# A change to a kernel

A Trainium2 kernel in raw Bass. Each change is traced through the code before it is run; then its result is given, and at the end why.

## The inputs

From the reference program:

~~~python
D_MODEL = 1024
BATCH = 1
SEQ = 128
DEPTH = 2
DEC_BATCH = 1
DEC_SEQ = 512
PAST_LEN = 128
GRID_W = 64
EPS = 1e-6
ROPE_THETA = 10000.0
QBLOCK = 128
NEG_INF = -1e30
NA_HEADS = 6
NA_DH = 64
NA_WIN_R = 8
NA_WIN_C = 16
NA_QB = NA_WIN_C
NA_KB = 2 * NA_WIN_C
NA_WIDTH = NA_HEADS * NA_DH
POOL_WINDOWS = (2, 4, 8, 16)
POOL_G = 64
POOL_WIDTH = POOL_G * len(POOL_WINDOWS)
MLA_HEADS = 6
MLA_NOPE = 64
MLA_ROPE = 32
MLA_QK = MLA_NOPE + MLA_ROPE
MLA_V = 64
MLA_Q_RANK = 256
MLA_KV_RANK = 128
MLA_WIDTH = MLA_HEADS * MLA_V
MIX_WIDTH = NA_WIDTH + POOL_WIDTH + MLA_WIDTH
IN_SPLITS = (NA_WIDTH, NA_WIDTH, NA_WIDTH, POOL_WIDTH, MLA_Q_RANK, MLA_KV_RANK, MLA_ROPE)
IN_WIDTH = sum(IN_SPLITS)
PEER_HEADS = 8
PEER_NKEYS = 128
PEER_NEXP = PEER_NKEYS * PEER_NKEYS
PEER_DKEY = 128
PEER_TOPK = 16
PEER_TOK_BLOCK = 128
kernel_name = 'hybrid_flow_backbone_step'
~~~

The reference program's inputs, by name, type and shape:

~~~text
x_prompt: float32 [1, 128, 1024]
x_sample: float32 [1, 512, 1024]
c: float32 [1, 1024]
cache_nat_k: float32 [1, 2, 128, 6, 64]
cache_nat_v: float32 [1, 2, 128, 6, 64]
cache_mla_ckv: float32 [1, 2, 128, 128]
cache_mla_krope: float32 [1, 2, 128, 32]
c_ctx: float32 [1024]
w_mod: float32 [2, 1024, 6144]
b_mod: float32 [2, 6144]
norm1: float32 [2, 1024]
norm2: float32 [2, 1024]
w_in: float32 [2, 1024, 1824]
na_q_norm: float32 [2, 64]
na_k_norm: float32 [2, 64]
na_rel_bias: float32 [2, 6, 15, 31]
pool_w: float32 [2, 4, 64, 64]
pool_scale: float32 [2, 256]
mla_cq_norm: float32 [2, 256]
mla_ckv_norm: float32 [2, 128]
mla_w_uq: float32 [2, 256, 6, 96]
mla_w_ukv: float32 [2, 128, 6, 128]
mla_q_norm: float32 [2, 96]
mla_k_norm: float32 [2, 96]
w_out: float32 [2, 1024, 1024]
peer_wq: float32 [2, 1024, 1024]
peer_subkeys: float32 [2, 2, 128, 64]
peer_u: float32 [2, 16384, 1024]
peer_v: float32 [2, 16384, 1024]
~~~

## The kernel

This version passes the check below. Parts that the changes do not touch are left out, as marked.

~~~python
import itertools
import numpy as np
import concourse.bass as bass
from concourse import mybir
from contextlib import ExitStack
P = 128
D = 1024
KC = D // P
LAYERS = 2
NB = 5
CTX = NB
NKB = NB + 1
GRID_W, ROWS, STRIP = 64, 8, 16
EPS = 1e-6
HEADS = 6
# ... lines 16 to 22 left out
PH, NKEYS, TOPK = 8, 128, 16
NEXP = NKEYS * NKEYS
# ... lines 25 to 31 left out
CHUNK = {f"m{i}": ("mod", 512 * i, 512) for i in range(12)}
CHUNK.update(A=("in", 0, WIDTH), B=("in", WIDTH, WIDTH), C=("in", 2 * WIDTH, WIDTH),
             D=("in", 3 * WIDTH, POOL_W + QR), E=("in", 3 * WIDTH + POOL_W + QR, KVR + ROPE),
# ... lines 35 to 38 left out
GROUP = ((0,), (1, 2, 3, 4))
TAILS = ((0,), (1,), (2,), (3, 4))
UNITS = LAYERS * NB * PH
# ... lines 42 to 53 stand in the diff
    if b == 0:
        return [0]
    if kind == "mla":
# ... lines 57 to 71 left out
class Steps:
    def __init__(self, sem, steps):
        self.sem, self.no = sem, {step: i + 1 for i, step in enumerate(steps)}
    def at(self, step):
        return self.no[step]
    def done(self, step):
        return self.sem, self.no[step]
class Slots:
    def __init__(self, full, turns):
        self.full, self.n = full, len(full)
        self.turns, self.no = turns, {key: i for i, key in enumerate(turns)}
    def slot(self, key):
        return self.no[key] % self.n
    def before(self, key):
# ... lines 86 to 89 left out
    def filled(self, key):
        return self.fills(key), self.no[key] // self.n + 1
class Banks:
    def __init__(self, full, free):
        self.full, self.free, self.n = full, free, len(full)
        self.at, self.turn, self.prior = {}, {}, {}
# ... lines 96 to 104 left out
        self.at[key], self.turn[key] = best, self.count[lead]
        self.prior[key] = [p for p in dict.fromkeys(self.latest[i] for i in best) if p is not None]
# ... lines 107 to 110 left out
    def before(self, key):
# ... lines 112 to 116 left out
    def filled(self, key):
        return self.full[self.lead(key)], self.turn[key]
# ... lines 119 to 164 left out
def heads_of(l, blocks):
    n, last = len(blocks), blocks[-1] == GROUP[1][-1]
# ... lines 167 to 223 left out
def blend(main, other):
    out, j = [], 0
    for i, step in enumerate(main):
        out += [step]
        while j < len(other) and (j + 1) * len(main) <= (i + 1) * len(other):
            out += [other[j]]
            j += 1
    return out + other[j:]
# ... lines 232 to 242 stand in the diff
    for step in row_steps(first, end):
        out += [step]
        if step[0] != "row" or step[1] % TOPK == TOPK - 1:
            continue
        share = total * (step[1] - first + 1) / n
        while i < len(mixer) and done + cost(mixer[i]) / 2 <= share:
            done += cost(mixer[i])
            out += [mixer[i]]
            i += 1
    return out + mixer[i:]
def prompt_attention(l):
# ... lines 254 to 265 left out
def whole_order():
    square, turn = norm1(0, GROUP[0])
    end = tail(0, 0)
# ... lines 269 to 343 left out
def build(nc, x_prompt, x_sample, c, c_ctx, cache_nat_k, cache_nat_v, cache_mla_ckv, cache_mla_krope,
# ... lines 345 to 347 left out
    f32, u32, i32 = mybir.dt.float32, mybir.dt.uint32, mybir.dt.int32
    ALU, ACT, AX = mybir.AluOpType, mybir.ActivationFunctionType, mybir.AxisListType
    with ExitStack() as ctx:
        def sb(name, free, dt=f32, parts=P):
            return ctx.enter_context(nc.sbuf_tensor(name, [parts, free], dt))
        sems = {}
        def sem(name):
            if name not in sems:
                sems[name] = ctx.enter_context(nc.semaphore(name))
            return sems[name]
# ... lines 358 to 360 left out
        HO = sb("h_or_mixed", NB * D)
        NA = sb("na_qkv", 5376)
        ML = sb("mla_qkv_or_x_and_queries", 8832)
        RI = sb("expert_rows", (U_RING + V_RING) * D)
        PQ = sb("first_queries", PH * P)
        WR = sb("weight_ring", SLOTS * KC * 512)
        SC = sb("scratch", 3776)
        GB = sb("bias_or_small_weights", 2304)
        TK = sb("topk", 1283)
# ... lines 370 to 376 stand in the diff
        poolw = sb("pool_weights", POOL_W)
        ckc = sb("cached_na_k", WIDTH)
# ... lines 379 to 392 left out
        nmax = sb("neg_max", 2)
        rsum = sb("row_sums", 2 * HEADS)
# ... lines 395 to 405 stand in the diff
                return HO[:, 0:D] if b else XP[:, :]
            at = (0, 3840, 4864)[b - 2]
            return ML[:, at:at + D]
        def x_home(l, b):
            rows_ = slice((b - 1) * P, b * P)
            return x_prompt if b == 0 else (x_mid if l else x_sample)[rows_, :]
        def pq_of(b):
            lo = (1024, 5888, 6912)[max(b - 2, 0)]
            at = PQ[:, :] if b < 2 else ML[:, lo:lo + D]
            return at.rearrange("p (h t) -> p h t", h=PH)
# ... lines 416 to 418 left out
        def chunk_view(no, n=512):
# ... lines 420 to 456 left out
        tk, t_o = {}, 512
        for name, n in (("cand", 256), ("left2", 256), ("sv", 32), ("si", 32), ("sif", 32), ("tv", 16), ("tj", 16),
                        ("ab", 32), ("abf", 32), ("pick", 32), ("ex", 16), ("flat", 16), ("nmx", 1), ("sum", 1),
                        ("inv", 1)):
            tk[name] = TK[:, t_o:t_o + n]
            t_o += n
        assert t_o == 1283
        tk["scores"], tk["left"], tk["hot"] = TK[:, 0:256], TK[:, 256:512], TK[:, 0:512]
        w_uq = GB[:, 0:1152].rearrange("p (k n) -> p k n", k=2)
        w_ukv = GB[:, 1152:1920]
        ropes = GB[:, 1920:1920 + 256].rearrange("p (b s n) -> p b s n", b=4, s=2)
        bias = GB[:, :].rearrange("p (h r j) -> p h r j", h=HEADS, r=ROWS)
# ... lines 469 to 476 stand in the diff
        def of_kind(*kinds):
            return [s for s in plan if s[0] in kinds]
        banks = Banks(family("bank_full", 4), family("bank_free", 4))
        for i, step in enumerate(plan):
# ... lines 481 to 490 left out
        for step in plan:
# ... lines 492 to 515 left out
        def prior(turns, key, n=1):
            i = turns.index(key)
            return turns[i - n] if i >= n else None
# ... lines 519 to 538 left out
        for step in plan:
# ... lines 540 to 548 left out
        xp_in, xs_in, vectors_in, subkeys_in, gains_in, const_in = (
            sem(n) for n in ("x_prompt_in", "x_sample_in", "vectors_in", "subkeys_in", "gains_in", "const_in"))
        x_in, x1_in = sem("x_to_norm_in"), sem("x_sample_first_in")
        gate_bias_in = family("gate_bias_in", 2)
        cached_in, cached_v_in, small_in, bias_in = (
            sem(n) for n in ("cached_in", "cached_v_in", "small_in", "bias_in"))
        weights_in = family("weights_in", SLOTS)
# ... lines 556 to 562 stand in the diff
        squares = Steps(sem("squares_ready"), [k for k in sq_turns if k[0] in ("A", "B", "uq", "ukv")])
        stat_biased = sem("stat_biased")
        rstd_ready = Steps(sem("rstd_ready"), stat_turns)
        tokens_scaled = Steps(sem("tokens_scaled"), [s[1:] for s in of_kind("nx")])
        keys_scaled = Steps(sem("keys_scaled"), of_kind("ks"))
        gained = Steps(sem("gain_applied"), [k for s in plan for k in (
            [s[1:]] if s[0] == "sc" and s[1] != "D" and not gain_at_turn(s[1], s[3]) else [("uq", *s[1:])] if s[0] == "us" else
            [("ukv", *s[1:])] if s[0] == "ks" else [])])
        roped = Steps(sem("roped"), [("uq" if s[0] == "us" else "ukv", *s[1:]) for s in of_kind("us", "ks")
                                     if 1 <= s[2] < NB])
        rope_step = sem("rope_step")
        pool_in_ready = Steps(sem("pool_in_ready"), [s[2:] if s[0] == "pr" else s[1:] for s in of_kind("pr", "pp")
                                                             if s[0] == "pp" or s[1] == "D" and not pooled_later(*s[2:])])
        rope_keys = Steps(sem("rope_keys_copied"), [s[2:] for s in of_kind("pr") if s[1] == "E"])
        values_ready = Steps(sem("mla_values_ready"), [s[1:] for s in of_kind("kp")])
        assembled = Steps(sem("keys_assembled"), [s[1:] for s in of_kind("kv")])
        biased_items = [s[1:] for s in items if s[2] == "na" and s[3] > 0]
        bias_added = Steps(sem("bias_added"), biased_items)
        mask_added = Steps(sem("mask_added"), biased_items)
        maxima = Steps(sem("maxima_ready"), [s[1:] for s in items])
        inv_ready = Steps(sem("inv_sums_ready"), rss.turns)
        attended = Steps(sem("head_attended"), [s[1:] for s in of_kind("pv") if s[4] < HEADS - 1])
        x_updated = Steps(sem("x_updated"), of_kind("o", "fin"))
        sum_gated = sem("peer_sum_gated")
        u_in, v_in = family("u_row_in", U_RING), family("v_row_in", V_RING)
# ... lines 588 to 594 stand in the diff
        topk_step, steps_allowed = sem("topk_step"), sem("steps_allowed")
        def position(key):
            unit = key[1]
            return when[("row", (unit - 3) * TOPK + TOPK - 1)] if unit > 2 else -1
# ... lines 599 to 617 left out
        v_turns = [[] for _ in range(V_RING + U_RING)]
        for r in range(ALL_ROWS):
            late = r - (ALL_ROWS - TOPK)
            v_turns[r % V_RING + (V_RING if late >= 0 and late // V_RING % 2 else 0)] += [r]
        v_place = {r: (i, no) for i, turns in enumerate(v_turns) for no, r in enumerate(turns)}
        def v_buffer(row):
            i = v_place[row][0]
            return v_ring[i] if i < V_RING else u_ring[i - V_RING]
        def v_fills(row):
            i = v_place[row][0]
            return v_in[i] if i < V_RING else u_in[i - V_RING]
        def v_landed(row):
            i, no = v_place[row]
            earlier = 0 if i < V_RING else ALL_ROWS // U_RING
            return v_fills(row), 16 * (earlier + no + 1)
# ... lines 633 to 640 stand in the diff
        @block.sync
        def _(sp):
            def weights(no):
                l, name, _ = chunks[no]
                matrix, first, n = CHUNK[name]
                arrays = {"mod": w_mod, "in": w_in, "out": w_out, "q": peer_wq}
                if no >= SLOTS:
                    sp.wait_ge(*multiplied(chunk_end[chunks[no - SLOTS]]))
                if matrix == "pool":
                    dst, src = chunk_view(no), t_pool[:, 8 * first:8 * first + 8, :]
                else:
                    dst = chunk_view(no, n)
                    src = arrays[matrix][l, :, first:first + n].rearrange("(k p) n -> p k n", p=P)
                sp.dma_start(dst, src).then_inc(weights_in[no % SLOTS], 16)
            def first_weights():
                for no in range(SLOTS):
                    weights(no)
# ... lines 658 to 668 stand in the diff
                sp.dma_start(sk_raw[:, :].rearrange("m (p k) -> m p k", p=2),
                             peer_subkeys[l].rearrange("p m k -> m p k")).then_inc(subkeys_in, 16)
            def load_prompt():
                sp.dma_start(XP[:, :], x_prompt).then_inc(xp_in, 16)
            def load_gains(l):
                if l:
                    sp.wait_ge(mask_added.sem, mask_added.at([k for k in biased_items if k[0] == l - 1][-1]))
                    sp.wait_ge(*banks.filled(("pv", l - 1, "na", NB - 1)))
                for a, n, src in ((G_NQ, DH, na_q_norm), (G_NK, DH, na_k_norm), (G_MQ, QK, mla_q_norm),
                                  (G_MK, QK, mla_k_norm), (G_CKV, KVR, mla_ckv_norm), (G_POOL, POOL_W, pool_scale)):
                    sp.dma_start(gains[:, a:a + n], src[l].partition_broadcast(P)).then_inc(gains_in, 16)
# ... lines 680 to 684 left out
            def load_gate_bias(l, which):
                if l:
                    sp.wait_ge(*x_updated.done(("fin", NB - 1) if which else ("o", 0, NB - 1, 1)))
                at = (3 * which + 2) * D
                sp.dma_start(gate_rows[:, which * D:(which + 1) * D],
                             b_mod[l, at:at + D].partition_broadcast(P)).then_inc(gate_bias_in[which], 16)
# ... lines 691 to 693 left out
            def load_cached(l):
                if l:
                    sp.wait_ge(*banks.filled(("pv", l - 1, "na", NB - 1)))
# ... lines 697 to 705 left out
            def load_x(l, b):
                if b == 1:
                    sp.wait_ge(tokens_ready, NB * l + 1)
# ... lines 709 to 712 left out
                if b == 2:
                    sp.wait_ge(*banks.filled(("pv", l, "mla", NB - 1)))
# ... lines 715 to 717 left out
            def load_bias(l):
                sp.wait_ge(*banks.filled(("ukv", l, CTX)))
                sp.wait_ge(*roped.done(("ukv", l, NB - 1)))
                for h in range(HEADS):
                    for r in range(ROWS):
                        src = bass.AP(tensor=rel_bias.tensor,
                                      offset=RB_PAD + (l * HEADS + h) * RB + (WIN_R - 1 - r) * (2 * WIN_C - 1) - STRIP,
                                      ap=[[2 * WIN_C - 1, ROWS], [1, STRIP], [1, SPAN]])
                        sp.dma_start(bias[:, h, r, :], src).then_inc(bias_in, 16)
# ... lines 727 to 739 left out
            def store_block(n):
# ... lines 741 to 743 left out
                sp.wait_ge(*x_updated.done(("fin", n)))
# ... lines 745 to 749 left out
            does = {"w0": first_weights, "lv": load_vectors, "lxp": load_prompt, "lg": load_gains, "lgb": load_gate_bias,
                    "k0": load_constants, "lc": load_cached, "lcv": load_cached_values, "lx": load_sample, "lX": load_x, "lb": load_bias,
                    "sc": store_keys, "pr": store_values, "st": store_block}
# ... lines 753 to 757 left out
            sp.wait_ge(y_out, 16 * NB)
            sp.wait_ge(k_out, 16 * LAYERS)
            sp.wait_ge(v_out, 16 * LAYERS)
            sp.wait_ge(latent_out, 32 * LAYERS)
            for i in range(4):
                sp.wait_ge(x_stored[i], 16)
# ... lines 764 to 771 stand in the diff
            g.affine_select(out=ident[:, :], in_=ident[:, :], compare_op=ALU.not_equal, fill=1.0,
                            base=0, pattern=[[-1, P]], channel_multiplier=1).then_inc(setup, 1)
            for l in range(LAYERS):
                g.memset(skT[l][:, :], 0.0).then_inc(setup, 1)
            g.iota(iota_i[:, :], [[1, 16]], base=0, channel_multiplier=0).then_inc(setup, 1)
            pool.wait_ge(setup, IOTA_I)
            g.tensor_copy(iota[:, :], iota_i[:, :]).then_inc(setup, 1)
# ... lines 779 to 782 left out
            def rstd(key, n, mul, add):
                pool.wait_ge(*stats.filled(key))
                if stats.before(key):
                    pool.wait_ge(*rows_scaled(stats.before(key)))
                g.tensor_scalar(stat_cols(stp, key, n), stat_cols(stat, key, n), mul, add,
                                ALU.mult, ALU.add).then_inc(stat_biased, 1)
                pool.wait_ge(stat_biased, rstd_ready.at(key))
# ... lines 790 to 802 left out
            def rope(key):
# ... lines 804 to 809 left out
                for s in range(2):
                    src = v.rearrange("p h (a s i) -> p h a s i", a=2, s=2)[:, :, :, 1 - s, :]
                    dst = turned.rearrange("p h (a s i) -> p h a s i", a=2, s=2)[:, :, :, s, :]
                    sin = ropes[:, b - 1, 1, :].rearrange("p (a s i) -> p a s i", a=2, s=2)[:, :, s, :]
                    for a in range(2):
                        g.tensor_tensor(dst[:, :, a, :], src[:, :, a, :],
# ... lines 816 to 822 left out
                pool.wait_ge(*roped.done(key))
            def rope_queries(l, b):
                rope(("uq", l, b))
# ... lines 826 to 832 stand in the diff
            def row_u(row):
                if row % TOPK == 0:
                    pool.wait_ge(idx_ready, row // TOPK + 1)
                if row >= U_RING:
                    pool.wait_ge(u_done, row - U_RING + 1)
                gather(peer_u, u_ring[row % U_RING], u_in[row % U_RING], row)
            def expert_row(r):
# ... lines 840 to 857 stand in the diff
        @block.scalar
        def _(sc):
            a_ = nc.scalar
# ... lines 861 to 864 left out
            def stat_free(key):
                if stats.before(key):
                    sc.wait_ge(*rstd_ready.done(stats.before(key)))
            def norm(k, l, b):
                key = (k, l, b)
                stat_free(key)
                if k == "n2":
# ... lines 872 to 874 left out
                    if prior(n2_turns, key):
                        sc.wait_ge(*banks.filled((*prior(n2_turns, key), 1)))
                    src, junk = xb(b), xn2
                elif b == 0:
                    if l:
                        sc.wait_ge(*x_updated.done(("fin", 0)))
                        sc.wait_ge(*x_updated.done(("fin", 1)))
                    else:
                        sc.wait_ge(xp_in, 16)
                    src, junk = xb(0), HO[:, 0:D]
                else:
                    if l:
                        sc.wait_ge(*x_updated.done(("fin", b)))
                    else:
                        sc.wait_ge(x_in, 64)
                    if b > (1 if l else 2):
                        sc.wait_ge(*banks.filled(("n1", l, b - 2, 1)))
                    elif l:
                        sc.wait_ge(*banks.filled(("n2", 0, NB - 1, 1)))
# ... lines 894 to 896 left out
                    src, junk = HO[:, b * D:(b + 1) * D], xn1(l, b)
                a_.activation(junk, src, ACT.Square, accum_out=stat_cols(stat, key, 1)).then_inc(stats.fills(key), 1)
# ... lines 899 to 904 left out
            def norm_evac(k, l, b):
# ... lines 906 to 909 left out
                sc.wait_ge(*mod_ready.done(("mcol", l, 3 if k == "n1" else 9)))
# ... lines 911 to 917 left out
            def squares_free(key):
                if prior(sq_turns, key):
                    sc.wait_ge(*stats.filled(prior(sq_turns, key)))
# ... lines 921 to 1012 left out
            def exponentials(l, kind, b, h):
# ... lines 1014 to 1018 left out
                if h == 0 and rss.before(rkey):
                    sc.wait_ge(*inv_ready.done(rss.before(rkey)))
                sc.wait_ge(*maxima.done(item))
                at = HEADS * rss.slot(rkey) + h
                src = bank(key) if n <= 512 else wide(key)
                a_.activation(prob[i % 2][:, 0:n], src[:, 0:n], ACT.Exp, bias=nmax[:, i % 2:i % 2 + 1],
                              accum_out=rsum[:, at:at + 1]).then_inc(banks.frees(key), 1)
# ... lines 1026 to 1037 left out
            def mixed_turn(l, b):
                if prior(ot_turns, (l, b)):
                    sc.wait_ge(*banks.filled(("o", *prior(ot_turns, (l, b)), 1)))
# ... lines 1041 to 1045 left out
            def queries_evac(l, t, h):
                key, n = ("q", l, t, h), len(TAILS[t])
                sc.wait_ge(*banks.filled(key))
                if n == 1:
                    if t == 1 or t == 0 and l:
                        before = (NB * l + t - 1 if t else 1) * PH + h
                        assert position(("score", before)) < when[key]
                        sc.wait_ge(*banks.filled(("score", before)))
# ... lines 1054 to 1061 left out
            def gate_exp(unit):
                sc.wait_ge(top_ready, unit + 1)
                a_.activation(tk["ex"], tk["tv"], ACT.Exp, bias=tk["nmx"],
                              accum_out=tk["sum"]).then_inc(gexp_ready, 1)
            def gelu(unit):
                e = unit % 2
                sc.wait_ge(u_done, (unit + 1) * TOPK)
                a_.activation(gel[:, e * TOPK:(e + 1) * TOPK], dots[:, e * TOPK:(e + 1) * TOPK],
                              ACT.Gelu_apprx_tanh).then_inc(gelu_ready, 1)
            def diagonal(row):
                unit, k = divmod(row, TOPK)
                if k < 2:
                    sc.wait_ge(weights_ready, unit + 1)
# ... lines 1075 to 1107 stand in the diff
        @block.vector
        def _(dve):
            v_ = nc.vector
            def heads(ap, n=HEADS):
                return ap.rearrange("p (h e) -> p h e", h=n)
            def vectors(l):
                if l == 0:
                    for i in range(4):
                        v_.memset(work[:, i, :], 0.0).then_inc(work_cleared, 1)
                    dve.wait_ge(setup, SET_UP)
                key = ("vec", l)
# ... lines 1119 to 1127 left out
            def mod_cols(l, m):
# ... lines 1129 to 1133 left out
                dve.wait_ge(*banks.freed(("vec", l)))
                dve.wait_ge(*banks.filled(key))
                ps = bank(key)
                def col(j):
# ... lines 1138 to 1144 left out
                v_.scalar_tensor_tensor(out=two(AB[:, a0:a0 + 16]), in0=two(abt[:, :]), scalar=1.0,
                                        in1=col(g0), op0=ALU.add, op1=ALU.mult).then_inc(mod_ready.sem, 1)
# ... lines 1147 to 1156 left out
            def norm(k, l, b):
                key = (k, l, b)
                dve.wait_ge(*rstd_ready.done(key))
                if k == "n2":
                    dst, src = xn2, xb(b)
                elif b == 0:
                    dst, src = xn1(l, 0), xb(0)
                else:
                    dst, src = xn1(l, b), HO[:, b * D:(b + 1) * D]
                v_.tensor_scalar(dst, src, stat_cols(rst, key, 1), None, ALU.mult).then_inc(tokens_scaled.sem, 1)
            def norm_evac(k, l, b):
# ... lines 1168 to 1171 left out
                dve.wait_ge(*mod_ready.done(("mcol", l, 3 if k == "n1" else 9)))
# ... lines 1173 to 1281 left out
            def score_maxima(l, kind, b, h):
# ... lines 1283 to 1287 left out
                if kind == "na" and b > 0:
# ... lines 1289 to 1291 left out
                    first = strips[0] - (b - 1) + 1
# ... lines 1293 to 1319 left out
            def head_values(l, kind, b, h):
# ... lines 1321 to 1323 left out
                at = HEADS * rss.slot(rkey)
# ... lines 1325 to 1349 left out
            def topk(unit):
                layer, done = unit // (NB * PH), [0]
# ... lines 1352 to 1363 left out
                src = [tk["scores"][:, p * NKEYS:(p + 1) * NKEYS] for p in range(2)]
# ... lines 1365 to 1401 left out
                v_.tensor_scalar(tk["nmx"], tv[:, 0:1], -1.0, None, ALU.mult).then_inc(top_ready, 1)
# ... lines 1403 to 1417 left out
                hot4 = tk["hot"].rearrange("p (s k a) -> p s k a", s=2, a=16)
                nums = tk["sif"].rearrange("p (s a) -> p s a", s=2).unsqueeze(2).broadcast_to([P, 2, 16, 16])
# ... lines 1420 to 1422 left out
                step(v_.tensor_reduce(tk["pick"], hot3, AX.X, ALU.add))
                yield
                after_step()
                step(v_.scalar_tensor_tensor(out=tk["flat"], in0=tk["pick"][:, 0:16], scalar=float(NKEYS),
# ... lines 1427 to 1436 stand in the diff
                after_step()
                v_.tensor_scalar(gate_st[:, of_unit(unit)], tk["ex"], tk["inv"], None, ALU.mult).then_inc(gates_ready, 1)
                assert done[0] == TOP_STEPS, done
            ahead = [iter(())]
            def first_topk(unit):
# ... lines 1442 to 1446 left out
                for _ in range(9):
                    next(ahead[0])
            def weights(unit):
# ... lines 1450 to 1456 stand in the diff
                dve.wait_ge(sum_copied, n + 1)
                for j in range(2):
# ... lines 1459 to 1461 left out
                for j in range(2):
                    dve.wait_ge(*banks.freed(("g", 1, l, b, j)))
# ... lines 1464 to 1472 stand in the diff
                dve.wait_ge(*v_landed(row))
                if first:
# ... lines 1475 to 1481 stand in the diff
                unit, k = divmod(r, TOPK)
                if r == 0:
                    ahead[0] = itertools.chain(ahead[0], topk(2))
                elif k == 0:
# ... lines 1486 to 1488 left out
                if r < ALL_ROWS:
                    if r % BLOCK_ROWS == 0:
                        dve.wait_ge(tokens_ready, r // BLOCK_ROWS + 1)
                    dve.wait_ge(u_in[r % U_RING], 16 * (r // U_RING + 1))
                    col = unit % 2 * TOPK + k
                    v_.tensor_tensor_reduce(out=u_ring[r % U_RING], in0=u_ring[r % U_RING], in1=tokens[:, :], scale=1.0,
                                            scalar=0.0, op0=ALU.mult, op1=ALU.add,
                                            accum_out=dots[:, col:col + 1]).then_inc(u_done, 1)
                if k == 1 and 1 <= unit <= UNITS:
# ... lines 1498 to 1515 stand in the diff
        @block.tensor
        def _(pe):
            t_ = nc.tensor
            def empty(key):
                for old in banks.before(key):
                    pe.wait_ge(*banks.freed(old))
                return bank(key)
            def transposes(key, views):
                dst = empty(key)
                for j, v in enumerate(views):
                    n = v.shape[1]
                    ins = t_.transpose(dst[0:n, j * P:(j + 1) * P], v, ident[:, :])
                ins.then_inc(banks.fills(key), 1)
            def vectors(l):
                if l == 0:
# ... lines 1531 to 1537 stand in the diff
                x_ = xn2 if k == "n2" else xn1(l, b)
                pe.wait_ge(*tokens_scaled.done((k, l, b)))
                for hf in range(2):
                    transposes((k, l, b, hf), [x_[:, (4 * hf + j) * P:(4 * hf + j + 1) * P] for j in range(4)])
# ... lines 1542 to 1553 left out
            def mod_columns(l, m):
# ... lines 1555 to 1559 left out
                for g in range(4):
                    col = (4 * j + g) * 2
# ... lines 1562 to 1565 left out
            def project(name, l, b):
# ... lines 1567 to 1570 left out
                if name == "A":
                    pe.wait_ge(*banks.freed(("n1", l, b, 0)))
                    pe.wait_ge(*banks.freed(("n1", l, b, 1)))
# ... lines 1574 to 1731 left out
            def gate(which, l, b, j):
# ... lines 1733 to 1735 left out
                at = which * D + j * 512
# ... lines 1737 to 1761 left out
            def peer_scores(unit):
# ... lines 1763 to 1767 left out
                t_.matmul(dst[:, 0:2 * NKEYS], pq_of(b)[:, h, :], skT[l][:, :], start=True,
                          stop=True).then_inc(banks.fills(key), 1)
            def finish(n):
                l, b = divmod(n, NB)
                for j in range(2):
                    gate(1, l, b, j)
            def expert_row(r):
                unit, k = divmod(r, TOPK)
                if r < ALL_ROWS and r % BLOCK_ROWS == 0:
                    pe.wait_ge(u_done, r)
# ... lines 1778 to 1803 stand in the diff
def _tables():
    def pooling(n):
        t = np.arange(n)
# ... lines 1807 to 1813 left out
    at = (np.arange(ROWS)[None, :, None] * GRID_W + np.arange(4)[:, None, None] * STRIP
# ... lines 1815 to 1874 left out
~~~

## The check

Each version is built for the chip and then run in the instruction-level simulator with its race detector on. The run must end, and the outputs must be finite and agree with the reference within bounds. A version can fail by a data race, a semaphore race, a deadlock, NaN or inf, wrong values, a read of memory that it has not written, or a refusal by the build. The simulator fills memory that was never written with NaN and refuses most reads of bytes that still belong to an earlier tile. The race detector takes semaphore waits and drains, with what follows from them, as order. Queue order serves between TensorE's matmuls and transposes, except in the row-tile case below; on another engine it does not order a compute instruction's write after an earlier compute instruction's read, whatever the distance. It also counts as data races, when nothing orders them, two engines on one PSUM bank and 32-partition quadrant, reads included; two matmuls from different row tiles of one tiling mode into one bank and quadrant; and two Pool instructions in which different Q7 cores both read or both write the same 16 partitions, the cores being counted from each operand's start partition. A wait on an engine's compute instruction covers its earlier compute instructions. Most reads of SBUF or PSUM bytes last written under another tensor's name are refused, padding included.

## Change 1, to the kernel above

~~~diff
--- before.py
+++ after.py
@@ -42,12 +42,25 @@
 BLOCK_ROWS = PH * TOPK
 ALL_ROWS = UNITS * TOPK
 U_RING, V_RING, DIAGS = 4, 4, 7
-V_LAG, DIAG_LAG = 20, 18
-SHARED_ROWS = ((ALL_ROWS - 20, ALL_ROWS),)
+V_LAG, DIAGS_AHEAD = 20, 2
+WEIGHT_UNITS = 10
+V_COUNT = ((19, 0), (112, 28), (400, 381), (661, 642), (760, 670), (980, 890), (ALL_ROWS - 1, ALL_ROWS - 20))
+SHARED_ROWS = ((60, 340, 4), (ALL_ROWS - 20, ALL_ROWS, 2))
 def added_by_dve(row):
-    return row % 2 == 1 and any(a <= row < e for a, e in SHARED_ROWS)
+    if row % BLOCK_ROWS < 4:
+        return False
+    return any(a <= row < e and row % every == every - 1 for a, e, every in SHARED_ROWS)
+DVE_ROWS = [r for r in range(ALL_ROWS) if added_by_dve(r)]
+SHARED_BLOCKS = {r // BLOCK_ROWS for r in DVE_ROWS}
 def shared_block(n):
-    return any(a // BLOCK_ROWS == n for a, e in SHARED_ROWS)
+    return n in SHARED_BLOCKS
+def v_rows_by(r):
+    if r >= ALL_ROWS - 1:
+        return min(r - (V_LAG - 1), ALL_ROWS)
+    if r < V_COUNT[0][0]:
+        return 0
+    (r0, n0), (r1, n1) = next((a, b) for a, b in zip(V_COUNT, V_COUNT[1:]) if a[0] <= r < b[0])
+    return min(n0 + (r - r0) * (n1 - n0) // (r1 - r0), r - (V_LAG - 1))
 def near(n):
     return list(range(max(0, n - 1), min(3, n + 1) + 1))
 def key_blocks(kind, b):
@@ -232,11 +245,20 @@
 def row_steps(first, end):
     out = []
     for r in range(first, end):
+        done, now = v_rows_by(r - 1), v_rows_by(r)
+        if V_LAG - V_RING <= r < V_LAG:
+            out += [("vg", r - V_LAG + V_RING)]
+        out += [("vg", j + V_RING) for j in range(done, now) if j + V_RING < ALL_ROWS]
         out += [("row", r)]
-        past = r - V_LAG - 2
-        if past >= 0 and past % BLOCK_ROWS == BLOCK_ROWS - 1:
-            out += [("fin", past // BLOCK_ROWS), ("st", past // BLOCK_ROWS)]
+        for j in range(done, now):
+            out += [("v", j)]
+            if j > 2 and (j - 2) % BLOCK_ROWS == BLOCK_ROWS - 1:
+                out += finish_block((j - 2) // BLOCK_ROWS)
+        if r == ALL_ROWS + V_LAG + 1:
+            out += finish_block(LAYERS * NB - 1)
     return out
+def finish_block(n):
+    return [("fin", n), ("st", n)]
 def weave(first, end, mixer):
     total = sum(cost(s) for s in mixer)
     out, i, done, n = [], 0, 0.0, end - first
@@ -370,7 +392,7 @@
         diags = sb("weight_diagonals", DIAGS * P)
         block_sum = sb("block_sum", D)
         gate_rows = sb("gate_rows", 2 * D)
-        rows = [sb(f"vec_rows{l}", P) for l in range(LAYERS)]
+        rows = sb("vec_rows", P)
         skT = [sb(f"subkeys_t{l}", 2 * NKEYS) for l in range(LAYERS)]
         cols = sb("vec_cols", P)
         gains = sb("gains", G_END)
@@ -395,11 +417,11 @@
         rinv = sb("inv_sums", HEADS)
         iota_i = sb("iota_i", 16, i32)
         iota = sb("iota", 16)
-        idx_st = sb("experts", 4 * TOPK, u32)
+        idx_st = sb("experts", WEIGHT_UNITS * TOPK, u32)
         gate_st = sb("gates", 4 * TOPK)
         dots = sb("dots", 2 * TOPK)
         gel = sb("gelu_dots", 2 * TOPK)
-        wgt = sb("expert_weights", 2 * TOPK)
+        wgt = sb("expert_weights", WEIGHT_UNITS * TOPK)
         x_mid = nc.dram_tensor("x_between_layers", (4 * P, D), f32).ap()
         def xb(b):
             if b < 2:
@@ -469,8 +491,10 @@
         work = ctx.enter_context(nc.psum_tensor("work", [P, 4, 512], f32))
         tokens = ctx.enter_context(nc.psum_tensor("tokens", [P, D], f32))
         acc = ctx.enter_context(nc.psum_tensor("expert_sum", [P, D], f32))
-        def of_unit(unit):
-            return slice(unit % 4 * TOPK, (unit % 4 + 1) * TOPK)
+        def of_unit(unit, n=4):
+            return slice(unit % n * TOPK, (unit % n + 1) * TOPK)
+        def weight_col(row):
+            return row // TOPK % WEIGHT_UNITS * TOPK + row % TOPK
         plan = whole_order()
         when = {step: i for i, step in enumerate(plan)}
         assert len(when) == len(plan)
@@ -556,7 +580,7 @@
         k_out, v_out, latent_out, y_out = (sem(n) for n in ("k_out", "v_out", "latent_out", "y_out"))
         x_stored = family("x_stored", 4)
         setup = sem("setup")
-        ROWS_CLEARED, IDENT_CLEARED, IDENTITY, SKT_CLEARED, IOTA_I, SET_UP = 2, 3, 5, 7, 8, 9
+        ROWS_CLEARED, IDENT_CLEARED, IDENTITY, SKT_CLEARED, IOTA_I, SET_UP = 1, 2, 4, 6, 7, 8
         work_cleared, picker = sem("work_cleared"), sem("picker_step")
         silu_done, vec_cols = sem("silu_done"), sem("vec_cols")
         mod_ready = Steps(sem("mod_cols_ready"), [s for s in of_kind("mcol") if s[2] in (3, 9)])
@@ -588,7 +612,7 @@
         u_done, tokens_ready = sem("u_rows_done"), sem("tokens_ready")
         pe_rows = [r for r in range(ALL_ROWS) if not added_by_dve(r)]
         summed = Steps(sem("v_rows_summed"), pe_rows)
-        added = Steps(sem("v_rows_added"), [r for r in range(ALL_ROWS) if added_by_dve(r)])
+        added = Steps(sem("v_rows_added"), DVE_ROWS)
         idx_ready, gelu_ready, weights_ready = sem("experts_ready"), sem("gelu_ready"), sem("expert_weights_ready")
         gates_ready, diag_ready, sum_copied = sem("gates_staged"), sem("diagonals_ready"), sem("peer_sum_copied")
         top_ready, gexp_ready = sem("top_ready"), sem("gate_exp_ready")
@@ -633,8 +657,10 @@
         last_of_pe = [max(r for r in pe_rows if r // BLOCK_ROWS == n) for n in range(LAYERS * NB)]
         def v_done(row):
             return added.done(row) if added_by_dve(row) else summed.done(row)
+        def last_by_pe(row):
+            return max(r for r in pe_rows if r <= row)
         def all_v_done(row):
-            last_pe = max(r for r in pe_rows if r <= row)
+            last_pe = last_by_pe(row)
             theirs = [r for r in added.no if r <= row]
             return [summed.done(last_pe)] + ([added.done(theirs[-1])] if theirs else [])
         block = ctx.enter_context(nc.Block())
@@ -658,11 +684,13 @@
             def load_vectors(l):
                 if l == 0:
                     sp.wait_ge(setup, ROWS_CLEARED)
+                else:
+                    sp.wait_ge(*banks.filled(("vec", l - 1)))
                 for a, n, src in ((V_BMOD, 48, b_mod[l]), (V_N1, KC, norm1[l]), (V_N2, KC, norm2[l]),
                                   (V_CQ, 2, mla_cq_norm[l]), (V_CTX, KC, c_ctx), (V_C, KC, c)):
-                    sp.dma_start(rows[l][a:a + n, :], src.rearrange("(j p) -> j p", p=P)).then_inc(vectors_in, 16)
+                    sp.dma_start(rows[a:a + n, :], src.rearrange("(j p) -> j p", p=P)).then_inc(vectors_in, 16)
                 for a, src in ((V_NQ, na_q_norm[l]), (V_NK, na_k_norm[l])):
-                    sp.dma_start(rows[l][a:a + 1, :].rearrange("o (h e) -> o h e", h=2),
+                    sp.dma_start(rows[a:a + 1, :].rearrange("o (h e) -> o h e", h=2),
                                  src.partition_broadcast(2).unsqueeze(0)).then_inc(vectors_in, 16)
                 if l:
                     sp.wait_ge(*banks.filled(("subk", l - 1)))
@@ -764,8 +792,7 @@
         @block.gpsimd
         def _(pool):
             g = nc.gpsimd
-            for l in range(LAYERS):
-                g.memset(rows[l][:, :], 0.0).then_inc(setup, 1)
+            g.memset(rows[:, :], 0.0).then_inc(setup, 1)
             g.memset(ident[:, :], 0.0).then_inc(setup, 1)
             g.memset(half[:, :], -0.5).then_inc(setup, 1)
             pool.wait_ge(setup, IDENT_CLEARED)
@@ -826,7 +853,7 @@
             def rope_keys_of(l, b):
                 rope(("ukv", l, b))
             def gather(table, buffer, row_in, row):
-                col = row // TOPK % 4 * TOPK + row % TOPK
+                col = weight_col(row)
                 g.indirect_dma_start(buffer, None, table,
                                      bass.IndirectOffsetOnAxis(ap=idx_st[:, col:col + 1], axis=0),
                                      ).then_inc(row_in, 16)
@@ -840,18 +867,17 @@
                 if r == 0:
                     for row in range(U_RING):
                         row_u(row)
-                v = r - V_LAG + V_RING
-                if 0 <= v < ALL_ROWS:
-                    i, no = v_place[v]
-                    if no:
-                        pool.wait_ge(*v_done(v_turns[i][no - 1]))
-                    elif i >= V_RING:
-                        pool.wait_ge(u_done, ALL_ROWS - U_RING + i - V_RING + 1)
-                    gather(peer_v, v_buffer(v), v_fills(v), v)
                 if r + U_RING < ALL_ROWS:
                     row_u(r + U_RING)
+            def v_gather(v):
+                i, no = v_place[v]
+                if no:
+                    pool.wait_ge(*v_done(v_turns[i][no - 1]))
+                elif i >= V_RING:
+                    pool.wait_ge(u_done, ALL_ROWS - U_RING + i - V_RING + 1)
+                gather(peer_v, v_buffer(v), v_fills(v), v)
             does = {"nx": norm, "pr": project, "up": queries_up, "kv": keys_up, "us": rope_queries,
-                    "ks": rope_keys_of, "row": expert_row}
+                    "ks": rope_keys_of, "row": expert_row, "vg": v_gather}
             for step in plan:
                 if step[0] in does:
                     does[step[0]](*step[1:])
@@ -1075,33 +1101,32 @@
                 no = summed.at(row) - 1
                 if no >= DIAGS:
                     sc.wait_ge(*summed.done(pe_rows[no - DIAGS]))
-                col, at = unit % 2 * TOPK + k, no % DIAGS
+                col, at = weight_col(row), no % DIAGS
                 a_.activation(diags[:, at * P:(at + 1) * P], ident[:, :], ACT.Copy,
                               scale=wgt[:, col:col + 1]).then_inc(diag_ready, 1)
             def expert_row(r):
                 unit, k = divmod(r, TOPK)
                 if k == 0 and 1 <= unit <= UNITS:
                     gelu(unit - 1)
-                if 0 <= r - DIAG_LAG < ALL_ROWS and not added_by_dve(r - DIAG_LAG):
-                    diagonal(r - DIAG_LAG)
                 if r == 1:
                     gate_exp(1)
                 if k == 10 and unit + 2 < UNITS:
                     gate_exp(unit + 2)
-                past = r - V_LAG
-                if past >= 0 and past % BLOCK_ROWS == BLOCK_ROWS - 1:
-                    n = past // BLOCK_ROWS
-                    if shared_block(n):
-                        return
+            def v_row(j):
+                for row in range(j + DIAGS_AHEAD if j else 0, min(j + DIAGS_AHEAD + 1, ALL_ROWS)):
+                    if not added_by_dve(row):
+                        diagonal(row)
+                n = j // BLOCK_ROWS
+                if j % BLOCK_ROWS == BLOCK_ROWS - 1 and not shared_block(n):
                     if n:
                         sc.wait_ge(*x_updated.done(("fin", n - 1)))
-                    sc.wait_ge(*summed.done(past))
+                    sc.wait_ge(*summed.done(j))
                     a_.activation(block_sum[:, :], acc[:, :], ACT.Copy).then_inc(sum_copied, 1)
             does = {"vec": vectors, "nx": norm, "nT": norm_evac, "mrow": mod_row_evac, "pr": project, "tu": turn,
                     "ct": cached_turn, "cq": latent_queries, "up": queries_up, "uT": queries_turn,
                     "ck": latent_keys, "kp": values, "kv": key_squares, "kT": keys_turn, "pd": pooled,
                     "s": exponentials, "pt": turn_probs, "ot": mixed_turn, "q": queries_evac, "ge": gate_exp,
-                    "row": expert_row}
+                    "row": expert_row, "v": v_row}
             for step in plan:
                 if step[0] in does:
                     does[step[0]](*step[1:])
@@ -1427,10 +1452,10 @@
                                              in1=tk["pick"][:, 16:32], op0=ALU.mult, op1=ALU.add))
                 yield
                 after_step()
-                if unit >= 4:
-                    for last in all_v_done((unit - 3) * TOPK - 1):
+                if unit >= WEIGHT_UNITS:
+                    for last in all_v_done((unit - WEIGHT_UNITS + 1) * TOPK - 1):
                         dve.wait_ge(*last)
-                v_.tensor_scalar(idx_st[:, of_unit(unit)], tk["flat"], float(layer * NEXP), None,
+                v_.tensor_scalar(idx_st[:, of_unit(unit, WEIGHT_UNITS)], tk["flat"], float(layer * NEXP), None,
                                  ALU.add).then_inc(idx_ready, 1)
                 dve.wait_ge(gexp_ready, unit + 1)
                 step(v_.reciprocal(tk["inv"], tk["sum"]))
@@ -1450,7 +1475,9 @@
                 mine = slice(unit % 2 * TOPK, (unit % 2 + 1) * TOPK)
                 dve.wait_ge(gates_ready, unit + 1)
                 dve.wait_ge(gelu_ready, unit + 1)
-                v_.tensor_tensor(wgt[:, mine], gel[:, mine], gate_st[:, of_unit(unit)],
+                if unit >= WEIGHT_UNITS:
+                    dve.wait_ge(diag_ready, summed.at(last_by_pe((unit - WEIGHT_UNITS + 1) * TOPK - 1)))
+                v_.tensor_tensor(wgt[:, of_unit(unit, WEIGHT_UNITS)], gel[:, mine], gate_st[:, of_unit(unit)],
                                  ALU.mult).then_inc(weights_ready, 1)
             def finish(n):
                 l, b = divmod(n, NB)
@@ -1464,9 +1491,9 @@
                 out = HO[:, b * D:(b + 1) * D] if b and l == 0 else xb(b)
                 v_.tensor_tensor(out, xb(b), block_sum[:, :], ALU.add).then_inc(x_updated.sem, 1)
             def add_row(row):
-                unit, k = divmod(row, TOPK)
-                col = unit % 2 * TOPK + k
-                first = added.no.get(row - 2) is None
+                unit, col = row // TOPK, weight_col(row)
+                before = prior(DVE_ROWS, row)
+                first = before is None or before // BLOCK_ROWS != row // BLOCK_ROWS
                 if first and row >= BLOCK_ROWS:
                     dve.wait_ge(*x_updated.done(("fin", row // BLOCK_ROWS - 1)))
                 dve.wait_ge(weights_ready, unit + 1)
@@ -1475,7 +1502,7 @@
                     v_.tensor_scalar(block_sum[:, :], v_buffer(row), wgt[:, col:col + 1], None,
                                      ALU.mult).then_inc(added.sem, 1)
                     return
-                dve.wait_ge(*added.done(row - 2))
+                dve.wait_ge(*added.done(before))
                 v_.scalar_tensor_tensor(out=block_sum[:, :], in0=v_buffer(row), scalar=wgt[:, col:col + 1],
                                         in1=block_sum[:, :], op0=ALU.mult, op1=ALU.add).then_inc(added.sem, 1)
             def expert_row(r):
@@ -1498,18 +1525,17 @@
                     weights(unit - 1)
                 for _ in range(2 if unit == 0 else 1):
                     next(ahead[0], None)
-                past = r - V_LAG
-                if past >= 0 and added_by_dve(past):
-                    add_row(past)
-                n = past // BLOCK_ROWS
-                if past >= 0 and past % BLOCK_ROWS == BLOCK_ROWS - 1 and shared_block(n):
-                    for last in all_v_done(past):
+            def v_row(j):
+                if added_by_dve(j):
+                    add_row(j)
+                if j % BLOCK_ROWS == BLOCK_ROWS - 1 and shared_block(j // BLOCK_ROWS):
+                    for last in all_v_done(j):
                         dve.wait_ge(*last)
                     v_.tensor_tensor(block_sum[:, :], acc[:, :], block_sum[:, :], ALU.add).then_inc(sum_copied, 1)
             does = {"vec": vectors, "mcol": mod_cols, "mrow": gate_row, "nx": norm, "nT": norm_evac, "pr": project, "pp": pool_part, "sc": scale,
                     "up": queries_up, "us": scale_queries, "kv": assemble, "ks": scale_keys, "py": pooled,
                     "s": score_maxima, "pt": turn_probs, "pv": head_values, "o": mixer_out, "top": first_topk,
-                    "fin": finish, "row": expert_row}
+                    "fin": finish, "row": expert_row, "v": v_row}
             for step in plan:
                 if step[0] in does:
                     does[step[0]](*step[1:])
@@ -1531,7 +1557,7 @@
                     pe.wait_ge(setup, IDENTITY)
                     pe.wait_ge(work_cleared, 4)
                 pe.wait_ge(vectors_in, 128 * (l + 1))
-                transposes(("vec", l), [rows[l][:, :]])
+                transposes(("vec", l), [rows[:, :]])
                 pe.wait_ge(subkeys_in, 16 * (l + 1))
                 transposes(("subk", l), [sk_raw[:, :]])
             def block_turn(k, l, b):
@@ -1778,26 +1804,27 @@
                     for kk in range(KC):
                         ins = t_.transpose(tokens[:, kk * P:(kk + 1) * P], hT(r // BLOCK_ROWS % NB, kk), ident[:, :])
                     ins.then_inc(tokens_ready, 1)
-                row = r - V_LAG
-                if 0 <= row < ALL_ROWS and not added_by_dve(row):
-                    n, first = divmod(row, BLOCK_ROWS)
-                    if first == 0 and n:
-                        pe.wait_ge(sum_copied, n)
-                    pe.wait_ge(diag_ready, summed.at(row))
-                    pe.wait_ge(*v_landed(row))
-                    at = (summed.at(row) - 1) % DIAGS
-                    for hf in range(2):
-                        ins = t_.matmul(acc[:, hf * 512:(hf + 1) * 512], diags[:, at * P:(at + 1) * P],
-                                        v_buffer(row)[:, hf * 512:(hf + 1) * 512],
-                                        start=first == 0, stop=row == last_of_pe[n])
-                    ins.then_inc(summed.sem, 1)
                 if k == TOPK - 1 and unit + 3 < UNITS:
                     peer_scores(unit + 3)
+            def v_row(row):
+                if added_by_dve(row):
+                    return
+                n, first = divmod(row, BLOCK_ROWS)
+                if first == 0 and n:
+                    pe.wait_ge(sum_copied, n)
+                pe.wait_ge(diag_ready, summed.at(row))
+                pe.wait_ge(*v_landed(row))
+                at = (summed.at(row) - 1) % DIAGS
+                for hf in range(2):
+                    ins = t_.matmul(acc[:, hf * 512:(hf + 1) * 512], diags[:, at * P:(at + 1) * P],
+                                    v_buffer(row)[:, hf * 512:(hf + 1) * 512],
+                                    start=first == 0, stop=row == last_of_pe[n])
+                ins.then_inc(summed.sem, 1)
             does = {"vec": vectors, "mrow": mod_rows, "mcol": mod_columns, "nT": block_turn, "pr": project, "pp": pool_part, "tu": turn,
                     "ct": cached_turn, "cq": latent_queries, "up": queries_up, "uT": queries_turn, "ck": latent_keys,
                     "kp": keys_up, "kT": keys_turn, "pd": pool_sums, "py": pooled, "s": scores, "pt": turn_probs,
                     "pv": head_values, "ot": mixed_turn, "o": mixer_out, "q": queries, "top": peer_scores,
-                    "score": peer_scores, "fin": finish, "row": expert_row}
+                    "score": peer_scores, "fin": finish, "row": expert_row, "v": v_row}
             for step in plan:
                 if step[0] in does:
                     does[step[0]](*step[1:])
~~~

### Trace

1. Hunks in order.
 - Constants: `DIAG_LAG` becomes `DIAGS_AHEAD`, `WEIGHT_UNITS = 10`, table `V_COUNT`, new `added_by_dve`, `v_rows_by`.
 - `row_steps`: emits separate `("vg", j)`, `("v", j)` and the `fin`/`st` pairs.
 - `rows`: one buffer instead of two. `idx_st` 64 to 160 columns, `wgt` 32 to 160.
 - `of_unit(unit, n)`, `weight_col`; `setup` constants shift by one; `added` from `DVE_ROWS`; `last_by_pe`.
 - SP: `load_vectors(1)` waits for `("vec", 0)`. Pool: one memset fewer, `gather` column, `v_gather`.
 - ACT: `v_row` with diagonals and the copy of `acc`. DVE: idx wait at 10 units, `diag_ready` wait in `weights`, `add_row`, `v_row`. PE: `rows`, `v_row`.

2. `setup` count. Pool now issues rows 1, ident 2, half 3, affine_select 4, two skT memsets 5 and 6, iota 7, copy 8. The constants read `1, 2, 4, 6, 7, 8`. They match.

3. Shared `rows`. Can layer 1's DMAs overwrite bytes the PE still reads? The only printed reader is `transposes(("vec", l), [rows[:, :]])`, which increments the full semaphore. SP waits `banks.filled(("vec", l - 1))` first. Rows no DMA fills keep the one memset's zeros. The `vec` 0 transpose needs `vectors_in` 128, all issued by `load_vectors(0)`, plus `setup` and `work_cleared`. The same function already waits for `("subk", 0)`, which follows `vec` 0 on PE, so this adds no new kind of dependence. Closed.

4. `v_rows_by` by hand. ALL_ROWS = 80*16 = 1280. r=19: min(0, 0)=0. r=20: 28//93=0. r=112: 28. r=400: 381. r=661: 642. r=760: 670. r=980: 890. r=1279: min(1260, 1280)=1260. r=1299: 1280. Each segment meets the next and is nondecreasing, so each `("v", j)` appears once. The steepest slopes are 353/288 and 370/299, hence at most two rows per step. The lag r minus count is at least 19 and peaks at 90.

5. `vg`. At r=16..19 the steps `vg` 0..3 appear. Afterwards `j + V_RING` covers 4..1279, each once. `fin` 0 follows v(129), `fin` 8 follows v(1153), and `fin` 9 comes at r=1301, the row step at which the old formula also gave it (1301-22=1279). j=1 would give -1 % 128 = 127, but `j > 2` stops it. Names are unique, so `len(when) == len(plan)` holds for these.

6. Is `vg` before `row` in the same group a cycle? Pool at `vg(j+4)` waits for `v_done(j)`, while v(j) comes after row r. DVE row r needs `u_in` of row r, gathered at Pool's step r-4, so it proceeds. v(j) needs its own gather, four V rows earlier. With two per step, `vg(j+5)` waits v(j+1), whose gather is also earlier. `row_u(r+4)` follows on Pool and is needed only at r+4. No cycle. Late rows: `vg(1268)` is emitted when j=1264 enters, at r=1284, after all u rows. It waits `u_done` 1277. Sound.

7. Does `v_gather` read an unwritten index? V gathers reach at most r-16, and Pool already waited `idx_ready` for that unit in `row_u`. Pool's own earlier wait orders it. Writer and readers both use slot unit % 10.

8. idx overwrite. `topk(unit)` waits `all_v_done((unit-9)*16-1)`, so unit-10's V rows are done and their gathers landed; DVE waited on `u_in` for the U gathers. Deadlock? The write for `unit` falls in the rows of unit-2, r >= 16*unit-32, and needs count 16*unit-144, which is a lag of 112 or more. The greatest printed lag is 90, plus one for the step before. The wait can always be met by v steps already in each queue.

9. `gate_st` keeps 4 slots but loses the wait from unit 4 on. Does anything still order its rewrite after the read in `weights(unit-4)`? That read is at row 16(unit-3)+1 on DVE; the rewrite is in the rows of unit-2. Queue order does not serve. However, `step(v_.reciprocal(...))` and `after_step()` come directly before the write. `topk_step` is stepped by DVE instructions after that read, and such a wait covers earlier ones. The body of `after_step` is left out; its use before the dependent reads of `tk["pick"]` and `tk["inv"]` implies the wait.

10. `wgt` rewrite. ACT readers: `diag_ready >= summed.at(last_by_pe(...))` is the last diagonal of unit-10; diagonals are issued in row order, so the count matches. The need at r=16*unit+17 is 161 rows back, reachable. DVE readers in `add_row`: `topk(unit)` earlier waited on `added` for unit-10. Both kinds are ordered.

11. `gel` has 2 slots: `gelu(unit)` waits `u_done` (unit+1)*16, and those DVE instructions follow `weights(unit-2)`. Closed.

12. Diagonals early? v(j) builds j+2 <= r-18. For row 16u this is r >= 16u+18, and `weights(u)` is issued at 16u+17. The `weights_ready` wait occurs at k<2; k=0 always belongs to PE. Seven slots wait on `summed` of seven PE rows before. Correct order.

13. DVE rows: 63, 67..127; 135..255; 263..339; odd 1261..1279. Rows 131 and 259 are excluded by `% 128 < 4`. Shared blocks are {0,1,2,9}. First row 63 writes an unused `block_sum`; 135, 263 and 1261 wait for `fin` 0, 1 and 8, emitted after in-block row 1, so ahead in DVE's queue. `before` lies in the same block otherwise. `start=first == 0` is always a PE row; last PE row of block 0 is 126.

14. `sum_copied` has two producers. Block 2 by DVE, block 3 by ACT: ACT waits `fin` 2, which waited for `sum_copied` 3. Block 9 by DVE waits `fin` 8. The increments are a chain. PE row 128n waits for n before overwriting `acc`, and DVE reads `acc` only after `all_v_done(j)`, so no bank conflict.

15. Delayed `fin` against the mixer. `fin` 0 moves from r=149 to about 196, `fin` 1 from 277 to 300; `fin` 2, 3, 4 stay at 405, 533, 661. Layer 1's prompt norm waits for `fin` 0 and 1. If it stood between rows 277 and 300 ACT, Pool and DVE would lock. The weave bounds are left out. Layer 0's last tail must have its first queries ready by row 351, and the table catches up by 400, but the printed lines do not settle this. The norms of layer 1's sample blocks need `fin` b, the last of them `fin` 4, unmoved at 661. `fin` 5 to 8 have no printed layer 1 mixer reader.

16. Space: +384 B idx, +512 B wgt, -512 B rows, net +384 B per partition. The total cannot be formed. The operands stay [P,1] and [P,16] in SBUF, legal as before.

17. Weighing. No fault follows from the printed lines. The riskiest new access is the rewrite of `wgt` ten units later, closed by `dve.wait_ge(diag_ready, ...)` together with the `added` wait in `topk`. Remaining doubt: the unseen place of layer 1's prompt norm (deadlock), and space. The forecast is a pass.

Verdict before the run: it passes the check (chance of passing: 80 in 100).

### Result

The version deadlocked.

~~~text
DeadlockException: Deadlock detected!
simulate(): machine quiescent with 17 timeline(s) still parked — deadlock:
  core 0 I-12687: parked on SemWait { wait: SyncWait { sync_type: semaphore, id: 101, ant_name: Some("bank_full1"), wait_mode: sem_ge_imm, wait_value: Some(93), wait_reg: None }, receive_overhead_ns: 8 }
  core 0 I-19039: parked on SemWait { wait: SyncWait { sync_type: semaphore, id: 144, ant_name: Some("rstd_ready"), wait_mode: sem_ge_imm, wait_value: Some(41), wait_reg: None }, receive_overhead_ns: 7 }
  core 0 I-231: parked on SemWait { wait: SyncWait { sync_type: semaphore, id: 103, ant_name: Some("bank_full3"), wait_mode: sem_ge_imm, wait_value: Some(66), wait_reg: None }, receive_overhead_ns: 0 }
[cut]
~~~

## Trying a fix

The printed part, cut after three of 17 timelines, shows waits for `bank_full1` 93, `rstd_ready` 41 and `bank_full3` 66; by the order of the blocks, likely ACT, DVE and SP. `rstd_ready` is stepped by Pool. Step 6 sees only `row` between `vg` and `v`, but `weave` inserts mixer steps directly after `("row", r)`. The plan thus reads `vg(j+4)`, `row`, mixer, `v(j)`. Pool stops in `v_gather(j+4)` at `v_done(j)`. A mixer norm then leaves DVE at `rstd_ready`, PE at `tokens_scaled` or a bank, and neither reaches `v(j)`. The list that emits `vg` before `row` sets this off. A sufficient repair is to leave no mixer step between `vg(j+4)` and `v(j)`. Moving only `vg` behind `row` does so and keeps the order of the steps that use banks.

~~~diff
--- before.py
+++ after.py
@@ -249,6 +249,6 @@
         if V_LAG - V_RING <= r < V_LAG:
             out += [("vg", r - V_LAG + V_RING)]
+        out += [("row", r)]
         out += [("vg", j + V_RING) for j in range(done, now) if j + V_RING < ALL_ROWS]
-        out += [("row", r)]
         for j in range(done, now):
             out += [("v", j)]
~~~

Pool now finishes the mixer steps of row r before it waits for `v_done(j)`, and the next steps on PE or DVE are `v(j)` and perhaps `fin`, which need nothing later from Pool. Each gather still precedes its `v` by four rows, its index is already awaited, and the bank turns and space stay as they were. The first four gathers wait for no V row. The remaining risk is the left-out place of layer 1's prompt norm against the later `fin` 1, or a race hidden by the deadlock. Chance of passing: 83 in 100.

The patched version passed the check.

The pass confirms that parting `vg` from `v` by mixer steps was the fault; it does not show which mixer step closed the cycle, and the patched version was not run on a chip. The patch cures the fault and keeps `V_COUNT` and the split steps. It gives up issuing V gathers ahead of row r's U gather and the mixer work woven there. The other place to mend is `weave`, which could insert only after the last step of a row's group; where a row has two V rows, an insertion after the first of them would still part `vg(j+5)` from `v(j+1)`.

## Why change 1 failed

The deciding rule comes from the code: a wait holds all later steps of its queue, so an order of steps is safe only if what a wait needs does not stand behind work that this queue must still do.

Before change 1, Pool's V gather and PE's V row stood in the same `row` step, and `weave` could put no mixer step between them. 

The Trainium skill's guide "Debugging Trainium Hangs" names unsatisfiable semaphore waits as a cause of hangs. A chip should hang too (not run).

The trace in hindsight. Step 6 went wrong. It asked 'Is `vg` before `row` in the same group a cycle?' and closed with "No cycle" after checking only row and V steps. It assumed that a group stays contiguous in the plan, which the printed `weave` refutes. Writing one woven group out for Pool, DVE and PE would have shown it.

Step 15 looked for a deadlock in the placement of `fin` against the prompt norm, which is a different cycle. The patched version keeps `v_rows_by` and those `fin` rows and passes, so that doubt was not a fault. Step 17's "No fault follows from the printed lines" falls with step 6. The sums of steps 4, 5, 8 and 10 recount correctly, if the 161 of step 10 is read as a lag behind the count; the row needed, 16*unit-145, stands 162 rows back.

To carry over. When one plan step is split into several and one half waits on another engine's half, check every function that can insert steps between the halves, and write out each queue with the inserted work in its place.
